# A change to a kernel

A Trainium2 kernel in Tile for eight cores. Each change is traced through the code before it is run; then its result is given, and at the end why.

## The inputs

From the reference program:

~~~python
D_MODEL = 1024
BATCH = 1
SEQ = 256
DEPTH = 2
HEAD_DIM = 64
MOBA_HEADS = 4
MOBA_BLOCK = 256
MOBA_TOPK = 3
SWA_Q_HEADS = 4
SWA_KV_HEADS = 2
SWA_WINDOW = 128
DIFF_HEADS = 4
DIFF_V_DIM = 2 * HEAD_DIM
A_Q = MOBA_HEADS * HEAD_DIM
B_Q = SWA_Q_HEADS * HEAD_DIM
B_KV = SWA_KV_HEADS * HEAD_DIM
C_QK = DIFF_HEADS * 2 * HEAD_DIM
C_V = DIFF_HEADS * DIFF_V_DIM
N_BRANCH = 3
SPLIT_SIZES = (A_Q, A_Q, A_Q, B_Q, B_KV, B_KV, C_QK, C_QK, C_V, N_BRANCH * D_MODEL)
IN_COLS = A_Q * 3 + B_Q + 2 * B_KV + 2 * C_QK + C_V + N_BRANCH * D_MODEL
D_FF = 2816
FFN_HALF = 0.5
ROPE_THETA = 10000.0
Q_BLOCK = 128
EPS = 1e-6
NEG = -1e30
kernel_name = "hybrid_moba_swa_diff_macaron"
_drawn_inputs = setup_float32
def setup_float32(seed: int = 0) -> dict:
    key = jax.random.key(0)
    ks = jax.random.split(key, 32)
    L, D, F, dh = DEPTH, D_MODEL, D_FF, HEAD_DIM
    def w(k, shape, fan_in):
        return jax.random.normal(k, shape, jnp.float32) * fan_in ** -0.5
    def gain(k, shape):
        return 1.0 + 0.02 * jax.random.normal(k, shape, jnp.float32)
    def small(k, shape, sc):
        return sc * jax.random.normal(k, shape, jnp.float32)
    return {
        "x": jax.random.normal(ks[0], (BATCH, SEQ, D), jnp.float32),
        "ffn1_norm": gain(ks[1], (L, D)),
        "ffn1_w_gate": w(ks[2], (L, D, F), D),
        "ffn1_w_up": w(ks[3], (L, D, F), D),
        "ffn1_w_down": w(ks[4], (L, F, D), F),
        "mix_norm": gain(ks[5], (L, D)),
        "w_in": w(ks[6], (L, D, IN_COLS), D),
        "moba_q_norm": gain(ks[7], (L, dh)),
        "moba_k_norm": gain(ks[8], (L, dh)),
        "swa_q_norm": gain(ks[9], (L, dh)),
        "swa_k_norm": gain(ks[10], (L, dh)),
        "swa_sinks": small(ks[11], (L, SWA_Q_HEADS), 0.5),
        "diff_q_norm": gain(ks[12], (L, dh)),
        "diff_k_norm": gain(ks[13], (L, dh)),
        "diff_lambda_q1": small(ks[14], (L, dh), 0.1),
        "diff_lambda_k1": small(ks[15], (L, dh), 0.1),
        "diff_lambda_q2": small(ks[16], (L, dh), 0.1),
        "diff_lambda_k2": small(ks[17], (L, dh), 0.1),
        "diff_subln": gain(ks[18], (L, DIFF_V_DIM)),
        "w_branch_a": w(ks[19], (L, A_Q, D), A_Q),
        "w_branch_b": w(ks[20], (L, B_Q, D), B_Q),
        "w_branch_c": w(ks[21], (L, C_V, D), C_V),
        "w_out": w(ks[22], (L, D, D), D),
        "ffn2_norm": gain(ks[23], (L, D)),
        "ffn2_w_gate": w(ks[24], (L, D, F), D),
        "ffn2_w_up": w(ks[25], (L, D, F), D),
        "ffn2_w_down": w(ks[26], (L, F, D), F),
    }
def setup_float32(seed=0):
    import zlib
    import numpy as np
    out = dict(_drawn_inputs(seed))
    spreads = {}
    factors = {'ffn1_norm': 3.959,
     'moba_q_norm': 8.0,
     'moba_k_norm': 8.0,
     'swa_q_norm': 8.0,
     'swa_k_norm': 8.0,
     'swa_sinks': 200.0,
     'diff_q_norm': 5.961,
     'diff_k_norm': 5.378,
     'diff_subln': 14.348,
     'ffn2_norm': 5.393}
    for name, (base, spread) in spreads.items():
        noise = np.random.default_rng([zlib.crc32(name.encode()), seed]).standard_normal(out[name].shape)
        drawn = base * np.exp(spread * noise) if base else spread * noise
        out[name] = __import__('jax').numpy.asarray(drawn.astype(out[name].dtype))
    for name, factor in factors.items():
        out[name] = (out[name] * factor).astype(out[name].dtype)
    return out
def setup_inputs():
    return {k: jnp.asarray(v).astype(jnp.bfloat16) for k, v in setup_float32(0).items()}
~~~

## The kernel

This version passes the check below. Parts that the changes do not touch are left out, as marked.

~~~python
import math
import numpy as np
from concourse import mybir
import concourse.bass as bass
A = mybir.ActivationFunctionType
OP = mybir.AluOpType
AX = mybir.AxisListType
F32, F16, BF, I32 = mybir.dt.float32, mybir.dt.float16, mybir.dt.bfloat16, mybir.dt.int32
G = [list(range(8))]
CORES = ("core_a", "core_b", "hbm")
MAGIC = 1597463007.0
def input_shard_spec():
# ... lines 13 to 21 left out
def _constants():
# ... lines 23 to 27 left out
    uni = np.zeros((128, 128 + 128 + 64 + 64), np.float32)
    uni[:, 0:128] = np.eye(128)
    uni[:, 128:256] = cs
    uni[:, 256:320] = np.concatenate([np.eye(64), np.eye(64)], 0)
    uni[:, 320:352], uni[:, 352:384] = -cs[:, 32:64], -cs[:, 96:128]
    per = np.zeros((8, 128, 64 + 16), np.float32)
    mask = np.zeros((8, 128, 2, 2, 256), np.float32)
    q = np.arange(128)[:, None]
    k = np.arange(256)[None]
    for c in range(8):
        swa, par = c >= 4, c % 2
        per[c, par * 64 + np.arange(64), np.arange(64)] = 1.0
        per[c, :, 64] = float(swa)
        per[c, :, 65] = float(not swa)
        per[c, 0:64, 66] = 1.0
        per[c, 64:, 67] = -1.0
        if swa:
            per[c, :, 68 + c - 4] = 1.0
        per[c, :, 72] = 0.0 if swa else -1e30
        for h in range(2):
            qa = h * 128 + q
            ok = (k <= qa) & ((qa - k < 128) if swa else True)
            mask[c, :, h, 0] = np.where(ok, 0.0, -1e30)
            qc = h * 128 + par * 64 + (q % 64)
            mask[c, :, h, 1] = np.where(k <= qc, 0.0, -1e30)
    return uni, per, mask.reshape(8, 128, 1024)
class Step:
    def __init__(self, eng, cost, deps, fn, lat, t0, bank):
        self.eng, self.cost, self.fn, self.lat, self.t0, self.bank = eng, cost, fn, lat, t0, bank
        self.deps = [d for d in deps if d is not None]
class Order:
    def __init__(self):
        self.steps = []
    def add(self, eng, cost, deps, fn, lat=0.14, t0=0.0, bank=None):
        s = Step(eng, cost, deps, fn, lat, t0, bank)
        s.n = len(self.steps)
        self.steps.append(s)
        return s
    def emit(self, plan, warm, nc_):
        if plan is None:
            import json
            print("JSON", json.dumps([[s.eng, s.cost, s.lat, s.t0, s.bank or "", [d.n for d in s.deps], s.half if hasattr(s, "half") else 0] for s in self.steps]))
            plan = [(s.n, 0, s.eng in ("EITHER", "ACT")) for s in self.steps]
        for n, fill, on_act in plan:
            s = self.steps[n]
            for i in range(fill):
                warm()
            n0 = len(nc_.cur_bb.bb.instructions)
            s.fn(on_act) if s.eng == "EITHER" else s.fn()
            li = [i.name for i in nc_.cur_bb.bb.instructions[n0:]]
            print("STEP", n, 0, s.eng, getattr(s, "half", 0), s.fn.__qualname__.split(".")[-1] if s.fn.__name__ != "f" else s.fn.__qualname__.split(".")[-3], li[0] if li else "-", li[-1] if li else "-")
PLAN = None
def kernel(tc, ins, outs):
    nc = tc.nc
    out = outs[0]
    V, S, GP, PE, SY = nc.vector, nc.scalar, nc.gpsimd, nc.tensor, nc.sync
    uni_np, per_np, mask_np = _constants()
    uni_d = nc.inline_tensor(uni_np, name="c_uni")
    per_d = nc.inline_tensor(per_np, name="c_per")
    idb_d = nc.inline_tensor(np.eye(128).astype(mybir.dt.np(BF)), name="c_idb")
    mask_d = nc.inline_tensor(mask_np.astype(mybir.dt.np(BF)), name="c_mask")
    pid = SY.partition_id()
    S.preload_act_table_set("natural_log_exp_and_others")
    x = ins["x"]
    pool = tc.sbuf_pool(name="w", bufs=1)
    w1 = tc.sbuf_pool(name="w1", bufs=1)
    psum = tc.psum_pool(name="ps", bufs=1)
    with pool as pool, w1 as w1, psum as psum:
        bank0a = psum.tile([128, 512], F32, name="bank0A")
        def bank(n):
            if n == "0A":
                return bank0a[:, 0:384]
            return psum.tile([128, 512], F32, name="bank" + n, tag="bank" + n)
        def st(shape, dt, name):
            return pool.tile(shape, dt, name=name)
        idb = st([128, 128], BF, "idb")
        uni = st([128, 384], F32, "uni")
        per = st([128, 80], F32, "per")
        xo = st([32, 1024], BF, "xo")
        grow = st([48, 128], BF, "grow")
        subl = st([128, 2], BF, "subl")
        S.dma_start(out=idb[:], in_=idb_d[:, :])
        for i, n in enumerate(["ffn1_norm", "mix_norm", "ffn2_norm"]):
            S.dma_start(out=grow[i * 16:(i + 1) * 16, :], in_=ins[n][:, :].rearrange("l (c p) -> (l c) p", p=128))
        for h in range(2):
            SY.dma_start(out=xo[h * 16:(h + 1) * 16, :], in_=x[0, bass.ds(pid * 16 + h * 128, 16), :])
        W = [dict(), dict()]
        finals = []
        issued = []
# ... lines 117 to 132 stand in the diff
                both = st([128, 8192], BF, f"wgu{f}")
                finals.append(both)
                gu = [both[:, k * 3072:(k + 1) * 3072].rearrange("p (c n) -> p c n", c=8) for k in range(2)]
            else:
                gu = [st([128, 8, 384], BF, f"w{m}{l}{f}") for m in "gu"]
            w = W[l][f] = dict(
                g=gu[0],
                u=gu[1],
                d=st([128, 3, 1024], BF, f"wd{l}{f}"),
            )
            gd = ins[f + "_w_gate"][l].rearrange("(c p) n -> p c n", p=128)
            ud = ins[f + "_w_up"][l].rearrange("(c p) n -> p c n", p=128)
            dd = ins[f + "_w_down"][l]
            GP.memset(w["g"][:, :, 352:384], 0.0)
            GP.memset(w["u"][:, :, 352:384], 0.0)
            for m, src in (("g", gd), ("u", ud)):
                for a in (0, 4):
                    wload(w[m][:, a:a + 4, 0:352], src[:, a:a + 4, :], (l, f, m), 2.82)
            for j in range(2):
                wload(w["d"][:, j, :], dd[j * 128:(j + 1) * 128, :], (l, f, "d"), 2.0)
            wload(w["d"][0:96, 2, :], dd[256:352, :], (l, f, "d"), 1.5)
        def load_mix(l):
            w = W[l]
            w["qkv"] = st([128, 8, 576], BF, f"wqkv{l}")
            w["gate"] = st([128, 8, 3, 128], BF, f"wgate{l}")
            w["bab"] = st([64, 8, 128], BF, f"wbab{l}")
            w["bc"] = st([128, 4, 128], BF, f"wbc{l}")
            w["out"] = st([128, 1024], BF, f"wo{l}")
            wi = ins["w_in"][l].rearrange("(c p) n -> p c n", p=128)
            hd = pid // 2
            swa = pid // 4
            srcs = [
                (0, 128, hd * 128 + 1280), (128, 128, hd * 128 + 1792),
                (256, 64, pid * 64 + swa * 512),
                (320, 64, pid * 64 * (1 - swa) + 256 + swa * (768 + (hd - 2) * 64)),
                (384, 64, pid * 64 * (1 - swa) + 512 + swa * (640 + (hd - 2) * 64)),
                (448, 128, hd * 128 + 2304),
            ]
            for o, n, s in srcs:
                for a in ((0, 4) if n > 64 else (0,)):
                    b = a + 4 if n > 64 else 8
                    wload(w["qkv"][:, a:b, o:o + n], wi[:, a:b, bass.ds(s, n)], (l, "mix", "qkv"), -1.0)
            for i in range(3):
                for a in (0, 4):
                    wload(w["gate"][:, a:a + 4, i, :], wi[:, a:a + 4, bass.ds(pid * 128 + 2816 + i * 1024, 128)], (l, "mix", "gate"), -1.0)
            wload(w["bab"][:, 0:4, :], ins["w_branch_a"][l].rearrange("(r p) n -> p r n", p=64), (l, "mix", "br"), -0.5)
            wload(w["bab"][:, 4:8, :], ins["w_branch_b"][l].rearrange("(r p) n -> p r n", p=64), (l, "mix", "br"), -0.5)
# ... lines 180 to 199 stand in the diff
        load_mix(1)
        load_ffn(1, "ffn2")
        ones = st([128, 128], BF, "ones")
        V.memset(ones[:], 1.0)
        c60 = st([128, 1], F32, "c60")
        V.memset(c60[:], 60.0)
        eps = st([128, 1], F32, "eps")
        V.memset(eps[:], 1e-6)
        def warm():
            PE.matmul(bank0a[:, 384:512], lhsT=ones[:], rhs=ones[:], start=True, stop=True)
        for i in range(36):
            warm()
        gps = bank("0A")
        PE.matmul(gps[:, 0:48], lhsT=grow[0:48, :], rhs=idb[0:48, 0:48], start=True, stop=True)
        gT = st([128, 50], F32, "gT")
        S.activation(out=gT[:, 0:48], in_=gps[:, 0:48], func=A.Copy)
        xT = [st([128, 8, 16], F32, f"xT{h}") for h in range(2)]
        for h in range(2):
            xps = bank("0B") if h == 0 else bank("1B")
            for c in range(8):
                PE.matmul(xps[:, c * 16:(c + 1) * 16], lhsT=xo[:, c * 128:(c + 1) * 128], rhs=idb[0:32, h * 16:h * 16 + 16], start=True, stop=True)
            V.tensor_copy(out=xT[h][:].rearrange("p c t -> p (c t)"), in_=xps[:, 0:128])
        idt = st([128, 128], F16, "id16")
        sel16 = st([128, 64], F16, "sel16")
        gsub = st([128, 2], F32, "gsub")
        CG, SG, coef, sinkc = {}, {}, {}, {}
        def small_tables():
            V.tensor_copy(out=idt[:], in_=idb[:])
            for l in range(2):
                V.tensor_scalar(out=gsub[:, l:l + 1], in0=subl[:, l:l + 1], scalar1=0.2 + 0.6 * math.exp(-0.3 * l), scalar2=None, op0=OP.mult)
            V.tensor_copy(out=sel16[:], in_=per[:, 0:64])
        def rope_tables(l):
            sflag, mflag = per[:, 64:65], per[:, 65:66]
            g6 = w1.tile([128, 6, 64], F32, name=f"g6_{l}", tag="g6")
            for d, s in ((0, 4), (2, 5)):
                GP.tensor_scalar(out=g6[:, d:d + 2], in0=gb[:, s:s + 1, l].to_broadcast([128, 2, 64]), scalar1=0.125 if d == 0 else 1.0, scalar2=None, op0=OP.mult)
            g6t = w1.tile([128, 2, 64], F32, name=f"g6t{l}", tag="g6t")
            for d, m, s in ((4, 0, 2), (5, 1, 3)):
                GP.tensor_scalar(out=g6[:, d], in0=gb[:, s, l], scalar1=sflag, scalar2=None, op0=OP.mult)
                GP.tensor_scalar(out=g6t[:, d - 4], in0=gb[:, m, l], scalar1=mflag, scalar2=None, op0=OP.mult)
            GP.tensor_tensor(out=g6[:, 4:6], in0=g6[:, 4:6], in1=g6t[:], op=OP.add)
            GP.tensor_scalar(out=g6[:, 4], in0=g6[:, 4], scalar1=0.125, scalar2=None, op0=OP.mult)
            for h in range(2):
                cg = CG[l, h] = st([128, 6, 2, 32], F16 if l else F32, f"cg{l}{h}")
                sg = SG[l, h] = st([128, 6, 2, 32], F16 if l else F32, f"sg{l}{h}")
                cos = uni[:, 128 + h * 64:128 + h * 64 + 32]
                sin = (uni[:, 320 + h * 32:352 + h * 32], uni[:, 128 + h * 64 + 32:128 + h * 64 + 64])
                g4 = g6[:].rearrange("p g (a d) -> p g a d", a=2)
# ... lines 248 to 250 left out
        def scalars(l):
# ... lines 252 to 254 left out
            for i in range(2):
                V.tensor_tensor(out=lp[:, i], in0=lb[:, 2 * i, l], in1=lb[:, 2 * i + 1, l], op=OP.mult)
            V.tensor_reduce(out=ls[:], in_=lp[:], axis=AX.X, op=OP.add)
            S.activation(out=ls[:], in_=ls[:], func=A.Exp)
            cf = st([128, 1], F32, f"cf{l}")
            V.scalar_tensor_tensor(out=cf[:], in0=ls[:, 0:1], scalar=li, in1=ls[:, 1:2], op0=OP.add, op1=OP.subtract)
            V.scalar_tensor_tensor(out=cf[:], in0=cf[:], scalar=per[:, 67:68], in1=per[:, 66:67], op0=OP.mult, op1=OP.add)
# ... lines 262 to 265 left out
            V.tensor_tensor(out=s4[:], in0=sk[:, l], in1=per[:, 68:72], op=OP.mult)
            V.tensor_reduce(out=sv[:], in_=s4[:], axis=AX.X, op=OP.add)
            V.tensor_scalar(out=sb[:], in0=sv[:], scalar1=1.0, scalar2=per[:, 72:73], op0=OP.mult, op1=OP.add)
# ... lines 269 to 274 left out
        class Half:
# ... lines 276 to 280 left out
            def add(self, eng, cost, deps, fn, lat=0.14, t0=0.0, bank=None):
                s = od.add(eng, cost, deps, fn, lat, t0, bank and f"{self.h}{bank}")
                s.half = self.h
                return s
            def bank(self, b):
                return bank(f"{self.h}{b}")
            def copy(self, n, deps, out, in_, bank, lat=0.14):
                def fn(on_act):
                    if on_act:
                        S.activation(out=out(), in_=in_(), func=A.Copy)
                    else:
                        V.tensor_copy(out=out(), in_=in_())
                return self.add("EITHER", (act(n), dve(n)), deps, fn, lat, bank=bank)
            def tile(self, shape, dt, name, tag=None):
                return w1.tile(shape, dt, name=f"{name}_{self.h}", tag=f"{tag or name}_{self.h}")
        def gather(H, *sends):
            h = H.h
            dsts = [w1.tile([t.shape[0], 8, t.shape[1]], t.dtype, name=f"ag{i}_{h}", tag=f"ag{i}_{h}") for i, t in enumerate(sends)]
            with tc.collective(replica_groups=G, shared_outs=[d[:] for d in dsts], sems=1, stream=f"s{h}") as cc:
                (recv,) = cc.sems
                inc = 0
                for d, t in zip(dsts, sends):
                    inc += cc.remote_dma_broadcast_einops(d[:], t, remote_sem=recv, repeat="R p f -> S p R f")
                cc.wait_inc(recv, inc, acquire=[d[:] for d in dsts])
            return dsts
        def alltoall(H, send, F, dt):
            dst = w1.tile([128, 8, F], dt, name=f"aa{H.h}", tag=f"aa{H.h}")
            with tc.collective(replica_groups=G, shared_outs=[dst[:]], sems=1, stream=f"s{H.h}") as cc:
                (recv,) = cc.sems
                inc = cc.remote_dma_broadcast_einops(dst[:], send, remote_sem=recv, rearrange="R p S f -> S p R f")
                cc.wait_inc(recv, inc, acquire=[dst[:]])
            return dst
        def exchange(H, size, deps, fn):
            p = H.add(PO, 0.3, deps, fn, lat=0.3)
            return H.add("DMA", size, [p], lambda: None, lat=0.45)
        def add_rsqrt(H, src, shape, scale, tag, dep, key, bank=None):
            n = int(np.prod(shape[1:]))
            def ln():
                y = H.T[key] = H.tile(shape, F32, "ry" + tag)
                S.activation(out=y[:], in_=src(), func=A.Ln, scale=scale, bias=eps[:])
            def ex():
                y = H.T[key]
                S.activation(out=y[:], in_=y[:], func=A.Exp, scale=-0.5)
            a = H.add(AC, act(n) + 0.04, [dep], ln, bank=bank)
            return a, H.add(AC, act(n), [a], ex)
        def add_norm(H, l, ni, hl, tmaj):
            h, T = H.h, H.T
            def sq():
                t = T["sq"] = H.tile([128, 8, 16], BF, "sq")
                S.activation(out=t[:], in_=xT[h][:], func=A.Square)
            def xg():
                t = T["xg"] = H.tile([128, 8, 16], F32, "xg")
                gcol = gT[:, ni * 16 + l * 8: ni * 16 + l * 8 + 8]
                V.tensor_tensor(out=t[:], in0=xT[h][:], in1=gcol.unsqueeze(2).to_broadcast([128, 8, 16]), op=OP.mult)
            def ss():
                sp = T["sp"] = H.bank("B")
                for c in range(8):
                    PE.matmul(sp[:, 0:16], lhsT=ones[:], rhs=T["sq"][:, c, :], start=(c == 0), stop=(c == 7))
            a = H.add(AC, act(128), H.x, sq, t0=5.0 + 0.7 * h)
            b = H.add(DV, dve(128), H.x, xg, t0=5.0 + 0.7 * h)
            c = H.add(PEe, 0.25, [a] + H.readers["B"], ss)
            d, e = add_rsqrt(H, lambda: T["sp"][:, 0:16], [128, 16], 1.0 / 1024, "n", c, "rn", "B")
            H.readers["B"] = [d]
            nx = 2 if hl else 1
            def scale():
                rb = T["rn"][:].unsqueeze(1).to_broadcast([128, 8, 16])
                if tmaj:
                    t = T["snd"] = H.tile([128, 16, 8, nx], F16, f"xs{nx}t", f"xs{nx}")
                    parts = [t[:, :, :, k].rearrange("p t c -> p c t") for k in range(nx)]
                else:
                    t = T["snd"] = H.tile([128, nx, 8, 16], F16, f"xs{nx}", f"xs{nx}")
                    parts = [t[:, k] for k in range(nx)]
                if not hl:
                    V.tensor_tensor(out=parts[0], in0=T["xg"][:], in1=rb, op=OP.mult)
                    return
                xn = H.tile([128, 8, 16], F32, "xn", "qsq")
                V.tensor_tensor(out=xn[:], in0=T["xg"][:], in1=rb, op=OP.mult)
                V.tensor_copy(out=parts[0], in_=xn[:])
                V.tensor_tensor(out=parts[1], in0=xn[:], in1=parts[0], op=OP.subtract)
            def send():
                t = T["snd"][:].rearrange("p a b c -> p (a b c)")
                d = gather(H, t)[0][:]
                if tmaj:
                    v = d.rearrange("p r (t c k) -> p (r t) c k", c=8, k=nx)
                    T["xs"] = [v[:, :, :, k] for k in range(nx)]
                else:
# ... lines 367 to 372 stand in the diff
            dt = F32 if hp else F16
            def down(n, b, c0, nc_):
                def f():
                    ps = T["dn", n] = H.bank(b)
                    for cc_ in range(nc_):
                        c = c0 + cc_
                        for k in range(KT):
                            PE.matmul(ps[:, cc_ * 128:(cc_ + 1) * 128], lhsT=lhs(k, c), rhs=rhs(k), start=(k == 0), stop=(k == KT - 1))
                return f
            def evac(n, c0, nc_):
                def out():
                    if "send" not in T:
                        T["send"] = w1.tile([128, 8, 8, 16], dt, name=f"send{h}", tag=f"send{h}")
                    return T["send"][:].rearrange("p r c t -> p c r t")[:, c0:c0 + nc_]
                def in_():
                    return T["dn", n][:, 0:nc_ * 128].rearrange("p (c r t) -> p c r t", c=nc_, r=8)
                return out, in_
            prev, ev = None, []
            for n, (b, c0, nc_) in enumerate((("C", 0, 3), ("D", 3, 3), ("B", 6, 2))):
                prev = H.add(PEe, 0.068 * nc_ * KT, [prev] + deps + H.readers[b], down(n, b, c0, nc_))
                e = H.copy(128 * nc_, [prev] + ev[:1], *evac(n, c0, nc_), b)
                ev.append(e)
                H.readers[b] = [e]
            def send():
                T["aa"] = alltoall(H, T.pop("send")[:].rearrange("p r c t -> p r (c t)"), 128, dt)
            x = exchange(H, 1.46 if hp else 0.73, ev, send)
            if hp:
                def red():
                    r = T["red"] = H.tile([128, 128], F32, "red", "qk")
                    V.tensor_reduce(out=r[:], in_=T["aa"][:].rearrange("p s f -> p f s"), axis=AX.X, op=OP.add)
                r = H.add(DV, dve(1024), [x], red)
            else:
                def red():
                    rp = T["red"] = H.bank("A")
                    for s in range(8):
                        PE.matmul(rp[:, 0:128], lhsT=idt[:], rhs=T["aa"][:, s, :], start=(s == 0), stop=(s == 7))
                r = H.add(PEe, 0.068 * 8, [x] + H.readers["A"], red)
            def upd():
                xf = xT[h][:].rearrange("p c t -> p (c t)")
                V.scalar_tensor_tensor(out=xf, in0=T["red"][:, 0:128], scalar=coef, in1=xf, op0=OP.mult, op1=OP.add)
            u = H.add(DV, dve(128), [r] + H.x, upd, bank=None if hp else "A")
            if not hp:
                H.readers["A"] = [u]
            H.x = [u]
        def add_sigmoid(H, z, n, tag, dep, bank, keep):
            T = H.T
            ztag = {"f0": "qt1", "f1": "qsq"}.get(tag)
            def clamp():
                T["z" + tag] = H.tile([128, n], F32, "z" + tag, ztag)
                V.tensor_scalar(out=T["z" + tag][:], in0=z(), scalar1=-60.0, scalar2=None, op0=OP.max)
            def clamp2(on_act):
# ... lines 424 to 427 left out
                S.activation(out=t[:], in_=z(), func=A.Relu, bias=c60[:])
            def e1():
                T["s" + tag] = H.tile([128, n], F32, "s" + tag, {"f0": "qt2", "f1": "sg"}.get(tag))
                S.activation(out=T["s" + tag][:], in_=T["z" + tag][:], func=A.Exp, scale=-1.0, **({"bias": c60[:]} if T.get("relu" + tag) else {}))
            def ln():
                S.activation(out=T["s" + tag][:], in_=T["s" + tag][:], func=A.Ln, bias=1.0)
            def e2():
                S.activation(out=T["s" + tag][:], in_=T["s" + tag][:], func=A.Exp, scale=-1.0)
# ... lines 436 to 490 left out
        def add_qkv(H, l, hp, kv):
# ... lines 492 to 497 left out
                def f():
                    t = T["pq", 0] = H.bank("A")
                    k_, tot = 0, 8 * nx
                    for c in range(8):
                        for k in range(nx):
                            PE.matmul(t[:, 0:256], lhsT=T["xs"][k][:, :, c], rhs=w["qkv"][:, c, 0:256], start=(k_ == 0), stop=(k_ == tot - 1))
                            k_ += 1
# ... lines 505 to 516 left out
            def sq(p, n):
                def f():
                    t = T["qsq", p] = H.tile([128, n, 64], F32, f"qsq{p}", "qsq" if p == 0 else "qsqb")
                    S.activation(out=t[:], in_=T["pq", p][:, 0:64 * n].rearrange("p (g d) -> p g d", g=n), func=A.Square)
                return f
            def ssum(p, n):
                def f():
                    t = T["qss", p] = H.tile([128, n], F32, f"qss{p}")
                    V.tensor_reduce(out=t[:], in_=T["qsq", p][:], axis=AX.X, op=OP.add)
                return f
            def t1(p, n):
                def f():
                    if p == 0 or ("qt1" not in T) or T["qt1l"] != l:
                        T["qt1"], T["qt1l"] = H.tile([128, 6, 2, 32], d2, f"qt1{l}", "qt1"), l
                        T["qt2"] = H.tile([128, 6, 2, 32], d2, f"qt2{l}", "qt2")
                    q6 = T["pq", p][:, 0:64 * n].rearrange("p (g a d) -> p g a d", g=n, a=2)
                    V.tensor_tensor(out=T["qt1"][:, 4 * p:4 * p + n], in0=q6, in1=CG[l, h][:, 4 * p:4 * p + n], op=OP.mult)
                return f
            def t2(p, n, a):
                def f():
                    q6 = T["pq", p][:, 0:64 * n].rearrange("p (g a d) -> p g a d", g=n, a=2)
                    V.tensor_tensor(out=T["qt2"][:, 4 * p:4 * p + n, a], in0=q6[:, :, 1 - a], in1=SG[l, h][:, 4 * p:4 * p + n, a], op=OP.mult)
                return f
            def radd(p, n):
                def f():
                    sl = slice(4 * p, 4 * p + n)
                    V.tensor_tensor(out=T["qt1"][:, sl], in0=T["qt1"][:, sl], in1=T["qt2"][:, sl], op=OP.add)
                return f
            def qscale(p, n):
                def f():
                    t = T["qk", p] = H.tile([128, 64 * n], F16, f"qk{p}", "qk" if p == 0 else "qkb")
                    V.tensor_tensor(out=t[:].rearrange("p (g d) -> p g d", g=n), in0=T["qt1"][:, 4 * p:4 * p + n].rearrange("p g a d -> p g (a d)"),
                                    in1=T["rq%d" % p][:].unsqueeze(2).to_broadcast([128, n, 64]), op=OP.mult)
                return f
            def trans(p):
                def f():
                    qk = T["qk", p]
                    if p == 1:
                        t = T["pt", 1] = H.bank("B")
                        PE.matmul(t[0:64, 0:128], lhsT=qk[:, 0:64], rhs=idt[:], start=True, stop=True)
                        PE.matmul(t[0:64, 128:256], lhsT=qk[:, 64:128], rhs=idt[:], start=True, stop=True)
                    else:
                        t = T["pt", 0] = H.bank("D")
                        PE.matmul(t[:, 0:64], lhsT=qk[:, 0:128], rhs=sel16[:], start=True, stop=True)
                        PE.matmul(t[:, 64:192], lhsT=qk[:, 128:256], rhs=idt[:], start=True, stop=True)
# ... lines 562 to 574 left out
            R = H.readers
            gemm = [H.add(PEe, 0.132 * 8 * nx, [x] + pieces[l, "mix", "qkv"] + R["A"], pqk(0))]
            gemm.append(H.add(PEe, 0.165 * 8 + (0.066 * 8 if hp else 0), [x, gemm[0]] + pieces[l, "mix", "qkv"] + R["B"], pqk1))
# ... lines 578 to 581 left out
            for p, n in ((0, 4), (1, 2)):
# ... lines 583 to 585 left out
                if p == 1:
                    vc = H.copy(192, [a], lambda: kv["v"][h][:], lambda: T["pq", 1][:, 128:320], "B")
                    rd.append(vc)
# ... lines 589 to 597 left out
                scales.append(qs)
                sums.append(s1)
# ... lines 600 to 605 left out
            q1, q0 = qs_
# ... lines 607 to 609 left out
            return q0, q1, gs
        def add_attn(H, l, hp, kv, q0, q1):
# ... lines 612 to 616 left out
            def s_ab():
                t = T["sab"] = H.bank("A")
                PE.matmul(t[:, 0:K], lhsT=T["qT", 1][:], rhs=kab[:, 0:K], start=True, stop=False)
                PE.matmul(t[:, 0:K], lhsT=idb[:], rhs=maskb[:, h, 0, 0:K], start=False, stop=True)
                PE.matmul(t[:, K:K + 1], lhsT=idb[:], rhs=sinkc[l][:], start=True, stop=True)
            def s_d():
# ... lines 623 to 626 left out
                PE.matmul(t[:, 0:K], lhsT=idb[:], rhs=maskb[:, h, 1, 0:K], start=False, stop=True, skip_group_check=True)
            def smax(i):
                def f():
                    t = T["st", i] = H.tile([128, 4], F32, f"st{i}")
                    V.tensor_reduce(out=t[:, 1:2], in_=T[("sab", "sd")[i]][:, 0:K + 1 - i], axis=AX.X, op=OP.max, negate=True)
                return f
            def sexp(i):
                def f():
                    t = T["st", i]
                    p = T["P", i] = H.tile([128, 257 - i], F16, f"P{i}", f"qt{i + 1}")
                    S.activation(out=p[:, 0:K + 1 - i], in_=T[("sab", "sd")[i]][:, 0:K + 1 - i], func=A.Exp, bias=t[:, 1:2], accum_out=t[:, 2:3])
                return f
            def srec(i):
                def f():
                    t = T["st", i]
                    V.reciprocal(out=t[:, 3:4], in_=t[:, 2:3])
                return f
            def diag(i):
                def f(on_act):
                    d = T["D", i] = H.tile([128, 64 if i else 128], F16, f"D{i}")
                    if i:
                        V.tensor_scalar(out=d[:], in0=uni[:, 256:320], scalar1=T["st", i][:, 3:4], scalar2=coef[l][:], op0=OP.mult, op1=OP.mult)
                    elif on_act:
                        S.activation(out=d[:], in_=uni[:, 0:128], func=A.Copy, scale=T["st", i][:, 3:4])
                    else:
                        V.tensor_scalar(out=d[:], in0=uni[:, 0:128], scalar1=T["st", i][:, 3:4], scalar2=None, op0=OP.mult)
# ... lines 653 to 655 left out
                def f():
                    t = T["pa", i] = H.bank("CD"[1 - i])
                    for kt in range(h + 1):
                        PE.matmul(t[:, kt * w:kt * w + w], lhsT=T["P", i][:, kt * 128:kt * 128 + 128], rhs=T["D", i][:], start=True, stop=True)
# ... lines 660 to 667 left out
                def f():
                    t = T["po", i] = H.bank("AB"[i])
                    for kt in range(h + 1):
                        if i:
                            PE.matmul(t[:, 0:64], lhsT=vs[kt][:, 64:192], rhs=T["aT", 1][:, kt * 64:kt * 64 + 64], start=(kt == 0), stop=(kt == h))
                        else:
                            PE.matmul(t[0:64, 0:128], lhsT=vs[kt][:, 0:64], rhs=T["aT", 0][:, kt * 128:kt * 128 + 128], start=(kt == 0), stop=(kt == h))
                return f
            sab = H.add(PEe, (0.05 + 0.00045 * K) * (f32 + 1), [q0] + [k["kab"] for k in ks] + R["A"] + [kv["scal"]], s_ab)
            sd = H.add(PEe, (0.05 + 0.00045 * K) * (2 * f32 + 1), [q1] + [k["kc"] for k in ks] + R["B"], s_d)
            av_ = []
            mm = T["mm"]
            for i, s, b in ((0, sab, "D"), (1, sd, "C")):
# ... lines 681 to 689 left out
                av_.append(H.add(PEe, 0.08 * (h + 1), [cp] + [k["v"] for k in ks] + R["AB"[i]], av(i)))
# ... lines 691 to 693 left out
            def osq():
                t = T["osq"] = H.tile([128, 64], BF, "osq")
                S.activation(out=t[:], in_=T["po", 1][:, 0:64], func=A.Square)
# ... lines 697 to 710 left out
            def send():
                T["od"] = gather(H, T["oc"][:], T["oab"][:])
            return exchange(H, 0.73, [o1, o6, mm["gate"]], send)
        def add_merge(H, l, ag, gs):
            T, R = H.T, H.readers
            w = W[l]
            def py():
                oc, oab = T["od"]
# ... lines 719 to 721 left out
                        PE.matmul(t[:, i * 128:(i + 1) * 128], lhsT=w["bab"][:, i * 4 + r, :], rhs=oab[:, i * 4 + r, :], start=(r == 0), stop=(r == 3))
                for r in range(4):
                    PE.matmul(t[:, 256:384].rearrange("p (a t) -> p a t", a=2), lhsT=w["bc"][:, r, :], rhs=oc[:, 2 * r:2 * r + 2, :], start=(r == 0), stop=(r == 3))
            def mul():
                t = T["gm"] = H.tile([128, 384], F16, "gm", "zg")
                V.tensor_tensor(out=t[:], in0=T["sg"][:], in1=T["py"][:, 0:384], op=OP.mult)
            def add1():
                t = T["gm"]
                V.tensor_tensor(out=t[:, 0:128], in0=t[:, 0:128], in1=t[:, 128:256], op=OP.add)
            def add2():
                t = T["gm"]
                m = T["mg"] = H.tile([128, 128], F16, "mg")
                V.tensor_tensor(out=m[:], in0=t[:, 0:128], in1=t[:, 256:384], op=OP.add)
            p = H.add(PEe, 0.068 * 12, [ag] + pieces[l, "mix", "br"] + R["A"], py)
            a = H.add(DV, dve(384), [p, gs], mul, bank="A")
            R["A"] = [a]
            b = H.add(DV, 0.14, [a], add1)
            c = H.add(DV, 0.14, [b], add2)
            add_residual(H, lambda k, c: w["out"][:, c * 128:(c + 1) * 128], lambda k: T["mg"][:], 1, 1.0, False, [c] + pieces[l, "mix", "out"])
        def add_out(H):
            T, h, R = H.T, H.h, H.readers
            def ob():
                t = T["ob"] = H.tile([128, 8, 16], BF, "ob")
                V.tensor_copy(out=t[:], in_=xT[h][:])
            def tr(i):
                def f():
                    t = T["pf", i] = H.bank("CD"[i])
                    for c in range(4):
                        PE.matmul(t[0:16, c * 128:(c + 1) * 128], lhsT=T["ob"][:, i * 4 + c, :], rhs=idb[:], start=True, stop=True)
                return f
            def ev(i):
                def out_():
                    if "of" not in T:
                        T["of"] = w1.tile([16, 1024], BF, name=f"of{h}", tag=f"send{h}")
                    return T["of"][:, i * 512:(i + 1) * 512]
                return out_, lambda: T["pf", i][0:16, :]
            def send():
                fin = finals[h][0:16, :].rearrange("p (r f) -> p r f", r=8)
                with tc.collective(replica_groups=G, shared_outs=[fin], sems=1, stream=f"s{h}") as cc:
                    (recv,) = cc.sems
                    inc = cc.remote_dma_broadcast_einops(fin, T["of"][:], remote_sem=recv, repeat="R p f -> S p R f")
                    cc.wait_inc(recv, inc, acquire=[fin])
                SY.dma_start(out=out[0, h * 128:(h + 1) * 128, :].rearrange("(r t) f -> t r f", t=16), in_=fin)
            a = H.add(DV, dve(128), H.x, ob)
            t0 = H.add(PEe, 0.27, [a] + R["C"], tr(0))
            t1 = H.add(PEe, 0.27, [a, t0] + R["D"], tr(1))
            e0 = H.copy(512, [t0], *ev(0), "C")
            e1 = H.copy(512, [t1], *ev(1), "D")
# ... lines 770 to 775 stand in the diff
            a = H0.add("GP", 9.0 if l == 0 else 7.0, [d or smalls], (lambda l: lambda: rope_tables(l))(l))
            b = H0.add(DV, 1.6, [smalls], (lambda l: lambda: (small_tables() if l == 0 else None, scalars(l)))(l), lat=0.5)
            d = a
            tb.append((a, b))
        for l in range(2):
# ... lines 781 to 786 stand in the diff
                q0, q1, gs = add_qkv(H, l, False, kv)
                ag = add_attn(H, l, hp, kv, q0, q1)
                add_merge(H, l, ag, gs)
            for H in halves:
                add_ffn(H, l, "ffn2", False, False)
        for H in halves:
            add_out(H)
        E_ = mybir.EngineType
        with tc.manual_schedule(engines={E_.PE, E_.Activation, E_.DVE}):
            od.emit(PLAN, warm, nc)
~~~

## The check

Each version is built for the chip and then run in the instruction-level simulator with its race detector on. The run must end, and the outputs must be finite and agree with the reference within bounds. A version can fail by a data race, a semaphore race, a deadlock, NaN or inf, wrong values, a read of memory that it has not written, or a refusal by the build. The simulator fills memory that was never written with NaN and refuses most reads of bytes that still belong to an earlier tile. Tile gives a tile its slot at its first write; tiles of one tag take their slots in the order in which the code first writes them, while other ready work may be reordered; a deadlock over slots is found when the kernel is built.

## Change 1, to the kernel above

~~~diff
--- before.py
+++ after.py
@@ -117,16 +117,24 @@
         FLY = 3
         od = Order()
         pieces = {}
+        EARLY, later, held = 4, [], []
         def wload(out, in_, key, kb, fly=FLY):
             n = len(issued)
-            d = (S if n < 2 else SY).dma_start(out=out, in_=in_)
-            if n >= fly:
-                tc.add_manual_dep(d.ins, issued[-fly][0].ins.name,
-                                  mybir.DependencyInfo(mybir.DependencyClass.Sync, mybir.DependencyReason.DATA),
-                                  reason="weight loads in flight")
+            def go():
+                d = (S if n < 2 else SY).dma_start(out=out, in_=in_)
+                if n >= fly:
+                    tc.add_manual_dep(d.ins, issued[n - fly][0].ins.name,
+                                      mybir.DependencyInfo(mybir.DependencyClass.Sync, mybir.DependencyReason.DATA),
+                                      reason="weight loads in flight")
+                issued[n][0] = d
             s = od.add("DMA", kb * 0.388 if kb > 0 else -kb * 0.728, [issued[-fly][1]] if n >= fly else [], lambda: None,
-                       lat=1.6, t0=0.9 + 0.4 * n if n < 2 else 3.0 + 0.4 * n)
-            issued.append((d, s))
+                       lat=1.6, t0=1.7 + 0.4 * n if n < 4 else 0.0)
+            issued.append([None, s])
+            if n < EARLY:
+                go()
+            else:
+                later.append(go)
+                held.append(s)
             pieces.setdefault(key, []).append(s)
         def load_ffn(l, f):
             if l == 0:
@@ -180,20 +188,23 @@
             wload(w["bc"][:], ins["w_branch_c"][l].rearrange("(r p) n -> p r n", p=128), (l, "mix", "br"), -1.0)
             wload(w["out"][:], ins["w_out"][l], (l, "mix", "out"), 2.0)
         load_ffn(0, "ffn1")
-        SY.dma_start(out=subl[:], in_=ins["diff_subln"][:, :].rearrange("l p -> p l"))
-        smalls = od.add("DMA", 4.0, [issued[-2][1]], lambda: None, lat=1.6)
-        SY.dma_start(out=uni[:], in_=uni_d[:, :])
-        SY.dma_start(out=per[:], in_=per_d[bass.ds(pid, 1), :, :].rearrange("o p f -> (o p) f"))
+        smalls = od.add("DMA", 4.5, [issued[-1][1]], lambda: None, lat=1.6)
+        held.append(smalls)
         gb = st([128, 6, 2, 64], BF, "gb")
-        for i, n in enumerate(["moba_q_norm", "moba_k_norm", "swa_q_norm", "swa_k_norm", "diff_q_norm", "diff_k_norm"]):
-            SY.dma_start(out=gb[:, i], in_=ins[n][:, :].partition_broadcast(128))
         lb = st([128, 4, 2, 64], BF, "lb")
-        for i, n in enumerate(["q1", "k1", "q2", "k2"]):
-            SY.dma_start(out=lb[:, i], in_=ins["diff_lambda_" + n][:, :].partition_broadcast(128))
         sk = st([128, 2, 4], BF, "sk")
-        SY.dma_start(out=sk[:], in_=ins["swa_sinks"][:, :].partition_broadcast(128))
         maskb = st([128, 2, 2, 256], BF, "maskb")
-        SY.dma_start(out=maskb[:].rearrange("p h m k -> p (h m k)"), in_=mask_d[bass.ds(pid, 1), :, :].rearrange("o p f -> (o p) f"))
+        def small_loads():
+            SY.dma_start(out=subl[:], in_=ins["diff_subln"][:, :].rearrange("l p -> p l"))
+            SY.dma_start(out=uni[:], in_=uni_d[:, :])
+            SY.dma_start(out=per[:], in_=per_d[bass.ds(pid, 1), :, :].rearrange("o p f -> (o p) f"))
+            for i, n in enumerate(["moba_q_norm", "moba_k_norm", "swa_q_norm", "swa_k_norm", "diff_q_norm", "diff_k_norm"]):
+                SY.dma_start(out=gb[:, i], in_=ins[n][:, :].partition_broadcast(128))
+            for i, n in enumerate(["q1", "k1", "q2", "k2"]):
+                SY.dma_start(out=lb[:, i], in_=ins["diff_lambda_" + n][:, :].partition_broadcast(128))
+            SY.dma_start(out=sk[:], in_=ins["swa_sinks"][:, :].partition_broadcast(128))
+            SY.dma_start(out=maskb[:].rearrange("p h m k -> p (h m k)"), in_=mask_d[bass.ds(pid, 1), :, :].rearrange("o p f -> (o p) f"))
+        later.append(small_loads)
         load_mix(0)
         load_ffn(0, "ffn2")
         load_ffn(1, "ffn1")
@@ -367,6 +378,7 @@
                     v = d.rearrange("p r (k c t) -> p k r c t", c=8, k=nx)
                     T["xs"] = [v[:, k] for k in range(nx)]
             f = H.add(DV, dve(128) * (3 if hl else 1), [b, e], scale)
+            T.setdefault("rel", f)
             return exchange(H, 0.73 * nx, [f], send)
         def add_residual(H, lhs, rhs, KT, coef, hp, deps):
             h, T = H.h, H.T
@@ -770,6 +782,7 @@
             exchange(H, 0.73, [e0, e1], send)
         halves = [Half(h) for h in range(2)]
         H0 = halves[0]
+        held_ = list(held)
         tb = []
         d = None
         for l in range(2):
@@ -781,6 +794,10 @@
             hp = l == 0
             for H in halves:
                 add_ffn(H, l, "ffn1", hp, hp)
+            if l == 0:
+                rel = od.add("SP", 0.01, [halves[1].T["rel"]], lambda: [f() for f in later], lat=0.5)
+                for st_ in held_:
+                    st_.deps.append(rel)
             kv = dict(kc=st([128, 256], F16, f"kc{l}"), kab=st([64, 256], F16, f"kab{l}"),
                       v=[st([128, 192], F16, f"v{l}{h}") for h in range(2)], steps=[None, None], tables=tb[l][0], scal=tb[l][1])
             for H in halves:
~~~

### Trace

1. The diff, hunk by hunk.
 - `wload`: the `dma_start` moves into a closure `go`. It runs at once for `n < EARLY` (4) and otherwise goes into `later`. `issued` entries become lists, and the planner step's `t0` changes. Every weight tile's writer is touched.
 - Small loads: `subl`, `uni`, `per`, `gb`, `lb`, `sk` and `maskb` are now written inside `small_loads`, which is appended to `later`.
 - `add_norm`: `T.setdefault("rel", f)` records the first scale step of each half.
 - `held_ = list(held)` copies the held planner steps.
 - Layer loop: after both halves' `ffn1` at `l == 0`, a step `rel` is added that runs all of `later`, and each held step gets `rel` as a dependency.
 No PSUM bank, pool tag or shape changes.

2. The index arithmetic in `go`. Is `issued[n - fly][0]` ever None when read?
 - For n=3, `issued[0][0]` was set by the immediate `go` of n=0.
 - For n=4, the first deferred load, `issued[1][0]` was set early. For n=7, `issued[4][0]` was set because `later` runs in list order.
 - The last load follows its third predecessor in the same way.
 - `n`, `out`, `in_` and `fly` are locals of each `wload` call, so the closures hold the right values. `issued[n]` exists before `go()` is called, since the append precedes it.
 This place holds.

3. Which loads are early? `load_ffn(0, "ffn1")` is the first caller. Its loop over g and u with `a in (0, 4)` makes n=0,1 (g) and n=2,3 (u). The `w["d"]` loads then take n=4, 5 and 6 (`j=0`, `j=1` and the 96-row remainder). So `wd0ffn1` is deferred, along with every mix, ffn2 and layer-1 weight. The memsets of columns 352:384 in g and u stay immediate and write only g and u.

4. When does `later` run? Only in the `rel` lambda, called through `s.fn()` in `Order.emit`. The call is `od.emit(PLAN, warm, nc)` with `PLAN = None` at module level. `emit` then builds `plan = [(s.n, 0, ...) for s in self.steps]`, which is the order of addition. `deps` is printed in the JSON but never consulted for emission. Hence appending `rel` to the `deps` of held steps moves no instruction, and the held steps' own functions are `lambda: None`.

5. Where does `rel` stand in that order? It is created in the layer loop after `for H in halves: add_ffn(H, l, "ffn1", hp, hp)` at l=0. Its number therefore exceeds that of every step added by both halves' first FFN and by the earlier `tb` loop. Its dependency on the scale step of half 1 is a hint for a planner, and with `plan` None the hint has no effect.

6. Question: does any step numbered below `rel` read a deferred tile? The `tb` loop adds `H0.add("GP", ..., rope_tables(l))` and the `small_tables`/`scalars` step for l=0 and l=1 before any FFN step.
 - `rope_tables(0)` emits `GP.tensor_scalar(out=g6[:, d:d + 2], in0=gb[:, s:s + 1, l]...)`, with s=4 on the first trip. It then uses `sflag = per[:, 64:65]`, and `cos` and `sin` from `uni`.
 - `small_tables` emits `V.tensor_scalar(... in0=subl[:, l:l + 1] ...)` and `V.tensor_copy(out=sel16[:], in_=per[:, 0:64])`.
 - `scalars` multiplies `lb[:, 2 * i, l]` and uses `sk`.
 The writers of `gb`, `per`, `uni`, `subl`, `lb` and `sk` are now all in `small_loads`, which has not run. Before the change those `SY.dma_start` lines were traced ahead of `emit`, so each read had a preceding write.

7. Could another line write these tiles first? `gb`, `lb`, `sk` and `maskb` come from `st(...)`, which only makes the tile. `uni`, `per` and `subl` are created beside `idb`, `xo` and `grow`, but only the last three get an immediate DMA in the printed lines. No memset in the printed lines touches the six tiles. Lines 13–21, 23–27, 248–250, 252–254, 262–265 and 269–274 are left out, but the first two ranges lie outside the kernel and the others sit within or just behind the table code that consumes these tiles. The suspicion does not close.

8. Could the framework order the read after the later DMA? Dependencies come from access history in traced order. A read traced before a write makes the later write wait for the read, not the reverse. The manual schedule covers PE, Activation and DVE. GpSimd work may be moved among ready instructions, but a write traced later that overlaps an earlier read cannot pass it. No semaphore wait is generated on a DMA that has not been traced.

9. The second place of the same kind is the down projection in the first FFN of each half. The body of `add_ffn` is left out. However, `add_residual`'s `down` runs matmuls with `lhsT=lhs(k, c)`, and the only down weight loaded is `w["d"]`. All of those steps precede `rel`, while `wd0ffn1` is loaded by n=4..6 inside `rel`. The left-out call hides the exact lambda, so the verdict does not rest on it; step 6 does.

10. The remaining consumers. The qkv, gate, branch and out weights, `maskb`, and the ffn2 and layer-1 weights are read by steps numbered after `rel`, so those reads follow their loads. `rel` itself is well formed: engine "SP" goes through `s.fn()`, its name is not "f", and `SY.dma_start` targets are SBUF tiles, which the Trainium skill allows for a DMA issued from SP. The moved HWDGE loads keep matching dtypes.

11. Weighing. The earliest fault is the read of `gb` by `rope_tables(0)`, closely followed by `subl`, `per` and `lb`. It is fixed by emission order, so no schedule avoids it. The tile has no written bytes, and under Tile it gets its slot only at a first write that is traced later. The forecast is a failure for a read of memory never written. A lesser possibility is that the build meets the slotless read first and reports it as a refusal or a slot deadlock.

Verdict before the run: it reads memory that it has not written, or goes out of bounds (chance of passing: 4 in 100).

### Result

The version read memory that it had not written, or went out of bounds.

~~~text
concourse.bass_interp.WorkerFailure: Worker process crashed during simulation: 1 (exit code 1), 2 (exit code 1), 3 (exit code 1), 4 (exit code 1), 5 (exit code 1), 6 (exit code 1), 7 (exit code 1), 8 (exit code 1)
Worker 1 raised RuntimeError: Attempt to read data for sbuf tensor subl_112 (id: 11) accessed memory that's uninitialized
(The other workers' errors are in this exception's `raised`, and on stderr.)
~~~

## Trying a fix

Step 6 found it: `subl_112` on worker 1 is the `subl` that `small_tables` reads before `small_loads` is traced. `emit` must put a dependency before its dependents; sorting its fallback plan by `deps` keeps the deferral and also serves `gb`, `per`, `lb` and the first down weights.

~~~diff
--- before.py
+++ after.py
@@ -68,5 +68,14 @@
             import json
             print("JSON", json.dumps([[s.eng, s.cost, s.lat, s.t0, s.bank or "", [d.n for d in s.deps], s.half if hasattr(s, "half") else 0] for s in self.steps]))
-            plan = [(s.n, 0, s.eng in ("EITHER", "ACT")) for s in self.steps]
+            plan, seen = [], set()
+            def visit(s):
+                if s.n in seen:
+                    return
+                seen.add(s.n)
+                for d in s.deps:
+                    visit(d)
+                plan.append((s.n, 0, s.eng in ("EITHER", "ACT")))
+            for s in self.steps:
+                visit(s)
         for n, fill, on_act in plan:
             s = self.steps[n]
~~~

The first held step pulls in `rel`, and `rel` pulls in the first norm of half 1 up to its scale step. All deferred loads are then traced before the table steps and both down projections. Only that norm and `rel` move; its tags and banks belong to half 1, and no tile or space total changes. The risk is a left-out initial dependency in `Half`, or dynamic load addresses traced inside the manual schedule. Both look small. Chance of passing: 84 in 100.

The patched version passed the check.

The pass confirms that emitting dependencies first puts the writes ahead of the reads; it was not run on a chip. The patch cures the fault and keeps the change's deferral. It gives up the emission order of the first norms: half 1 now comes before half 0. No run showed the down weights being read too early; step 9 rests there on left-out lines. A plan passed in explicitly is still not checked against `deps`.

## Why change 1 failed

The order in which accesses are traced decides: a write traced after a read of the same bytes waits for that read, and the read never waits for the write. A `deps` entry counts only where the list in force follows it, and the list that stood in for `PLAN = None` followed the order of addition.

The original passed with `None` because those DMAs were issued directly, before `emit`.

A chip would be harmed (not run): the code orders the load after the read, so the gains would be computed from leftover SBUF bytes.

The trace in hindsight. The forecast was right. Steps 4 to 6 decided it, and they hold.

Step 11 says "The earliest fault is the read of `gb`". That holds for emission order, but the reported read is of `subl`, which the step ranked as following; VectorE and GpSimd run independently.

The result settles step 11's doubt about a refusal or slot deadlock: the build went through and the simulator raised the error.

Step 9's second fault rests on left-out lines and no run showed it by itself. In the patched version the deferred loads are traced before any down projection, so it cannot arise there. Step 7 also touched left-out lines, but the message bears it out for `subl`.

To carry over. When loads are deferred into a step of an emission list, check that the list actually in force places that step before every step that reads those tiles; a `deps` entry that `emit` only prints orders nothing.
